# A change to a kernel

A Trainium2 kernel in Tile. Each change is traced through the code before it is run; then its result is given, and at the end why.

## The inputs

From the reference program:

~~~python
D_MODEL = 1024
BATCH = 1
SEQ = 1024
DEPTH = 1
DEC_BATCH = 8
DEC_SEQ = 1
PAST_LEN = 8192
PAGE_SIZE = 128
D_A = D_MODEL
CHUNK = 128
GW_A = 128
G_A = D_A // GW_A
D_B = D_MODEL
H_B = 16
BW_B = D_B // H_B
CONV_W = 4
C_RG = 8.0
EPS = 1e-6
SPLIT_SIZES = (D_A, D_A, D_A, D_B, D_B, D_MODEL, D_MODEL)
SPLIT_IDX = tuple(int(s) for s in np.cumsum(SPLIT_SIZES)[:-1])
D_IN = int(sum(SPLIT_SIZES))
kernel_name = "hybrid_gmlp_rglru_decoder_step"
_drawn_inputs = setup_inputs
def setup_inputs(seed: int = 0) -> dict:
    key = jax.random.key(seed)
    ks = jax.random.split(key, 24)
    f32 = jnp.float32
    n = lambda k, shape, s: jax.random.normal(k, shape, f32) * s
    a0 = jax.random.uniform(ks[19], (DEPTH, D_B), f32, 0.9, 0.999)
    p = a0 ** (1.0 / C_RG)
    lam = jnp.log(p) - jnp.log1p(-p)
    return {
        "x_prompt": n(ks[0], (BATCH, SEQ, D_MODEL), 1.0),
        "x_sample": n(ks[1], (DEC_BATCH, DEC_SEQ, D_MODEL), 1.0),
        "c_prompt": n(ks[2], (BATCH, D_MODEL), 1.0),
        "c_sample": n(ks[3], (DEC_BATCH, D_MODEL), 1.0),
        "state_rglru_h": n(ks[4], (DEPTH, DEC_BATCH, D_B), 0.5),
        "state_conv": n(ks[5], (DEPTH, DEC_BATCH, CONV_W - 1, D_B), 1.0),
        "w_ada": n(ks[6], (DEPTH, D_MODEL, 3 * D_MODEL), 0.5 * D_MODEL ** -0.5),
        "b_ada": n(ks[7], (DEPTH, 3 * D_MODEL), 0.01),
        "norm_g": 1.0 + n(ks[8], (DEPTH, D_MODEL), 0.05),
        "w_in": n(ks[9], (DEPTH, D_MODEL, D_IN), D_MODEL ** -0.5),
        "v_norm_g": 1.0 + n(ks[10], (DEPTH, D_A), 0.05),
        "w_s": n(ks[11], (DEPTH, G_A, CHUNK, CHUNK), CHUNK ** -0.5),
        "b_s": 1.0 + n(ks[12], (DEPTH, G_A, CHUNK), 0.1),
        "conv_w": n(ks[13], (DEPTH, CONV_W, D_B), CONV_W ** -0.5),
        "conv_b": n(ks[14], (DEPTH, D_B), 0.01),
        "w_rg_a": n(ks[15], (DEPTH, H_B, BW_B, BW_B), BW_B ** -0.5),
        "b_rg_a": n(ks[16], (DEPTH, D_B), 0.01),
        "w_rg_x": n(ks[17], (DEPTH, H_B, BW_B, BW_B), BW_B ** -0.5),
        "b_rg_x": n(ks[18], (DEPTH, D_B), 0.01),
        "lam": lam,
        "w_pa": n(ks[20], (DEPTH, D_A, D_MODEL), D_A ** -0.5),
        "w_pb": n(ks[21], (DEPTH, D_B, D_MODEL), D_B ** -0.5),
        "w_out": n(ks[22], (DEPTH, D_MODEL, D_MODEL), D_MODEL ** -0.5),
        "final_g": 1.0 + n(ks[23], (D_MODEL,), 0.05),
    }
def setup_inputs(seed=0):
    import zlib
    import numpy as np
    out = dict(_drawn_inputs(seed))
    spreads = {}
    factors = {'b_s': 4.782, 'b_rg_a': 31.678, 'b_rg_x': 8.0}
    for name, (base, spread) in spreads.items():
        noise = np.random.default_rng([zlib.crc32(name.encode()), seed]).standard_normal(out[name].shape)
        drawn = base * np.exp(spread * noise) if base else spread * noise
        out[name] = __import__('jax').numpy.asarray(drawn.astype(out[name].dtype))
    for name, factor in factors.items():
        out[name] = (out[name] * factor).astype(out[name].dtype)
    return out
~~~

## The kernel

This version passes the check below. Parts that the changes do not touch are left out, as marked.

~~~python
from contextlib import ExitStack
import concourse.bass as bass
import concourse.tile as tile
from concourse import mybir
from concourse.masks import make_identity
from concourse._compat import with_exitstack
F32 = mybir.dt.float32
F32R = mybir.dt.float32r
AF = mybir.ActivationFunctionType
ALU = mybir.AluOpType
P = 128
D = 1024
KT = D // P
NP = 1024
NS = 8
T = NP + NS
NT = NP // P
CH = T // 3
QW = T // 4
QP = NP // 4
HT = T // 2
HD = 512
NF = 2
EPS = 1e-6
EVAC_PRIO = 400
C_RG = 8.0
NSLOT = 36
O_U, O_V, O_GA, O_XB, O_GB, O_ZA, O_ZB = (i * D for i in range(7))
V_SH, V_SC, V_NG, V_CB, V_BE, V_BO, V_LAM, V_CW, V_END = 0, 8, 16, 24, 32, 40, 48, 56, 88
class InOrder:
    def __init__(self, tc, eng, on):
        self.tc, self.eng, self.on = tc, eng, on
    def __getattr__(self, name):
        f = getattr(self.eng, name)
        def call(*args, **kwargs):
            ins = f(*args, **kwargs)
            if self.on[0]:
                self.last = self.tc.keep_in_program_order(ins).ins
            return ins
        return call
@with_exitstack
# ... lines 42 to 75 left out
):
    nc = tc.nc
    in_order = [False]
    V, A, TE = (InOrder(tc, e, in_order) for e in (nc.vector, nc.scalar, nc.tensor))
    G, S = (InOrder(tc, e, in_order) for e in (nc.gpsimd, nc.sync))
    const = ctx.enter_context(tc.tile_pool(name="const", bufs=1))
    slots = ctx.enter_context(tc.tile_pool(name="slots", bufs=NSLOT))
    sml = ctx.enter_context(tc.tile_pool(name="sml", bufs=2))
    psp = [None]
    drm = ctx.enter_context(tc.tile_pool(name="drm", bufs=1, space=bass.MemoryType.DRAM))
    win = w_in[0]
    wada = w_ada[0]
    def ctile(shape, name, dt=F32):
        return const.tile(shape, dt, tag=name, name=name)
    def slot(name, shape=None, dt=F32):
        t = slots.tile([P, T], dt, tag="s", name=name)
        if shape is None:
            return t[:, 0:T]
        n = 1
        for d in shape[1:]:
            n *= d
        v = t[:, 0:n]
        if len(shape) == 3:
            v = v.rearrange("p (a b) -> p a b", a=shape[1])
        elif len(shape) == 4:
            v = v.rearrange("p (a b c) -> p a b c", a=shape[1], b=shape[2])
        return v
    def bank(name):
        if pairs_of_banks[0]:
            return pair_bank(name)[:, 0, :]
        return psp[0].tile([P, HD], F32, tag="ps", name=name)
    def pair_bank(name):
        return psp[0].tile([P, 2, HD], F32, tag="pp", name=name)
    phase = ExitStack()
    ctx.push(phase)
    pairs_of_banks = [False]
    aux, wst = [None], [None]
    def new_phase(bufs=8):
        phase.close()
        pairs_of_banks[0] = bufs == 4
        psp[0] = phase.enter_context(
            tc.tile_pool(
                name="psp", bufs=bufs, space=bass.MemoryType.PSUM, reuse_waits="tile"
            )
        )
        for pool, name in ((wst, "wst"), (aux, "aux")):
            pool[0] = phase.enter_context(tc.tile_pool(name=name, bufs=4, reuse_waits="tile"))
    new_phase()
    def half_tile(name):
        return aux[0].tile([P, HT], F32, tag="fk", name=name, bufs=5 if pairs_of_banks[0] else 3)
    def tok8(tt):
        return tt // 2 * QW + tt % 2 * P
    def tok(tt):
        return (tt % 4) // 2 * QW + tt % 2 * P
    def split(hi, lo, src):
        A.activation(hi, src, AF.Copy)
        V.tensor_tensor(lo, src, hi.bitcast(F32), ALU.subtract)
    last_w = [None]
    def load_raw(name, shape, parts):
        raw = wst[0].tile(shape, F32, tag="raw", name=f"raw_{name}", bufs=4)
        for dst, src in parts(raw):
            last_w[0] = S.dma_start(out=dst, in_=src).ins
        return raw
    def load_split(name, shape, parts):
        raw = load_raw(name, shape, parts)
        hi = wst[0].tile(shape, F32R, tag="wf", name=f"hi_{name}", bufs=4)
        lo = wst[0].tile(shape, F32R, tag="wf", name=f"lo_{name}", bufs=4)
        split(hi[:], lo[:], raw[:])
        return hi, lo
    def load_w(name, w2d, col):
        return load_split(
            name,
            [P, KT, P],
            lambda r: [(r[:], w2d[:, col : col + P].rearrange("(k p) n -> p k n", p=P))],
        )
    def product(name, w, xs):
        hi, lo = w
        for c in range(3):
            ps = bank(f"ps_{name}_{c}")
            sl = slice(c * CH, (c + 1) * CH)
            n = 0
            for k in range(KT):
                xh, xl = xs[k]
                for lhs, rhs in ((hi, xh), (hi, xl), (lo, xh)):
                    TE.matmul(
                        ps[:, :CH], lhs[:, k, :], rhs[:, sl], start=(n == 0), stop=(n == 3 * KT - 1)
                    )
                    n += 1
            yield ps[:, :CH], sl
    ident = ctile([P, P], "ident")
    make_identity(nc, ident)
    nhalf = ctile([P, 2], "nhalf")
    G.memset(nhalf, -0.5)
    wup = bank("wup")
    def warm(n):
        for _ in range(n):
            TE.matmul(wup[:, 0:P], ident, ident, start=True, stop=True)
    pre_act = ctile([P, 2], "pre_act")
    A.activation(pre_act, nhalf, AF.Silu)
    def inv_rms(name, ss, rows, n):
        ms = sml.tile([P, 8], F32, tag="ms", name=f"ms_{name}", bufs=4)
        rs = sml.tile([P, 8], F32, tag="rs", name=f"rs_{name}", bufs=4)
        V.tensor_scalar(ms[:rows, :n], ss, 1.0 / D, EPS, ALU.mult, ALU.add)
        G.tensor_tensor(
            rs[:rows, :n], ms[:rows, :n], nhalf[:rows, 0:1].broadcast_to([rows, n]), ALU.pow
        )
        return rs[:rows, :n]
    crow = sml.tile([72, P], F32, tag="rows", name="crow")
    nc.sync.dma_start(out=crow[0:64, :], in_=c_sample.rearrange("b (k p) -> (b k) p", p=P))
    nc.sync.dma_start(out=crow[64:72, :], in_=c_prompt.rearrange("b (k p) -> (b k) p", p=P))
    def ada_parts(kt, half):
        rows = wada[half * HD : (half + 1) * HD]
        return lambda r: [
            (
                r[:, :, j * P : (j + 1) * P],
                rows[:, j * D + kt * P : j * D + (kt + 1) * P].rearrange("(k p) n -> p k n", p=P),
            )
            for j in range(2)
        ]
    def ada_raw(kt):
        out = []
        for q in range(2):
            if kt < 8:
                raw = slot(f"raw_ada{kt}_{q}", [P, 4, 2 * P])
            else:
                raw = wst[0].tile([P, 4, 2 * P], F32, tag="raw", name=f"raw_ada{kt}_{q}", bufs=4)
            for dst, src in ada_parts(kt, q)(raw):
                last_w[0] = nc.sync.dma_start(out=dst, in_=src).ins
            out.append(raw)
        return out
    adas = {}
    def ada_hi(kt, q):
        hi = wst[0].tile([P, 4, 2 * P], F32R, tag="wf", name=f"hi_ada{kt}_{q}", bufs=4)
        A.activation(hi[:], adar[kt][q][:], AF.Copy)
        adas[kt, q] = [hi]
    def ada_lo(kt, q):
        lo = wst[0].tile([P, 4, 2 * P], F32R, tag="wf", name=f"lo_ada{kt}_{q}", bufs=4)
        V.tensor_tensor(lo[:], adar[kt][q][:], adas[kt, q][0][:].bitcast(F32), ALU.subtract)
        adas[kt, q].append(lo)
    def ada_split(kt, q):
        ada_hi(kt, q)
        ada_lo(kt, q)
    in_order[0] = True
    A.activation(crow, crow, AF.Silu)
    scp = ctile([P, KT, 42], "scp", F32R)
    scf = ctile([P, KT, 10], "scf")
    G.memset(scp[:].bitcast(F32), 0.0)
    psc = bank("psc")
    TE.transpose(psc[:, 0:72], crow, ident[0:72, 0:72])
    pscv = psc[:, 0:72].rearrange("p (b k) -> p k b", b=9)
    V.tensor_copy(scf[:, :, 0:9], pscv)
    A.activation(scp[:, :, 0:9], pscv, AF.Copy)
    V.tensor_tensor(scp[:, :, 32:41], pscv, scp[:, :, 0:9].bitcast(F32), ALU.subtract)
    warm(3)
    junk = ctile([P, D], "junk", mybir.dt.bfloat16)
    def x_src(tt):
        return x_prompt[0, tt * P : (tt + 1) * P, :] if tt < NT else x_sample[:, 0, :]
    xts = {}
    def x_load(tt):
        if tt in (6, 7):
            xt = aux[0].tile([P, D], F32, tag="x", name=f"x{tt}", bufs=2)
        else:
            xt = slot(f"x{tt}", [P, D])[0 : P if tt < NT else NS]
        xts[tt] = xt
        last_w[0] = nc.sync.dma_start(out=xt, in_=x_src(tt)).ins
    xrs = {}
    def x_sq(tt):
        rows = P if tt < NT else NS
        ss = xrs[tt] = sml.tile([P, 1], F32, tag="ssx", name=f"ssx{tt}", bufs=4)[:rows]
        A.activation(junk[:rows], xts[tt], AF.Square, accum_out=ss)
    def x_ms(tt):
        xrs[tt] = inv_rms(f"x{tt}", xrs[tt], P if tt < NT else NS, 1)
    def x_rms(tt):
        x_sq(tt)
        x_ms(tt)
    def x_scale(tt, eng):
        eng.tensor_scalar(xts[tt], xts[tt], xrs[tt], None, ALU.mult)
    vec = ctile([P, V_END], "vec")
    def vec_load(eng, parts):
        a = parts[0][0]
        e = parts[-1][0] + parts[-1][1].shape[0] // P
        vrow = sml.tile([e - a, P], F32, tag="rows", name=f"vrow{a}")
        for off, src in parts:
            if isinstance(src, tuple):
                c0 = src[2]
                with tc.issue_after(last_w[0]):
                    for q in range(2):
                        eng.dma_start(
                            out=vrow[off - a : off - a + KT, 64 * q : 64 * q + 64],
                            in_=src[q].rearrange("(k p) -> k p", p=P)[:, c0 : c0 + 64],
                        )
                continue
            n = src.shape[0] // P
            if eng is not G:
                with tc.issue_after(last_w[0]):
                    eng.dma_start(
                        out=vrow[off - a : off - a + n, :], in_=src.rearrange("(k p) -> k p", p=P)
                    )
                continue
            eng.dma_start(
                out=vrow[off - a : off - a + n, :], in_=src.rearrange("(k p) -> k p", p=P)
            )
        return vrow, a, e
    def vec_fin(vrow, a, e):
        ps = bank(f"vec{a}")
        TE.transpose(ps[:, 0 : e - a], vrow, ident[0 : e - a, 0 : e - a])
        A.activation(vec[:, a:e], ps[:, 0 : e - a], AF.Copy)
    vl0 = vec_load(G, [(V_SH, b_ada[0, 0 : 2 * D]), (V_NG, norm_g[0])])
    adar = {0: ada_raw(0)}
    x_load(0)
    wvr = {}
    def wv_raw(kt):
        raw = wvr[kt] = wst[0].tile([P, 2, HD], F32, tag="raw", name=f"raw_wv{kt}", bufs=4)
        for half in range(2):
            c0 = O_V + half * HD
            last_w[0] = nc.sync.dma_start(
                out=raw[:, half], in_=win[kt * P : (kt + 1) * P, c0 : c0 + HD]
            ).ins
    wv_raw(0)
    x_load(1)
# ... lines 296 to 316 left out
    def ada_full(kt, q):
        if q == 0:
            adaps[kt] = bank(f"ada{kt}")
        for k in range(4):
            TE.matmul(
                adaps[kt][0:9, 0 : 2 * P],
                scf[:, 4 * q + k, 0:9],
                adar[kt][q][:, k, :],
                start=(q == 0 and k == 0),
                stop=(q == 1 and k == 3),
            )
    ats = {}
    def ada_at(kt):
        ps = adaps[kt]
        at = ats[kt] = sml.tile([9, 2, P], F32, tag="at", name=f"at{kt}", bufs=1)
        atv = at[:].rearrange("p j n -> p (j n)")
        if kt < NF:
            A.activation(atv, ps[0:9, 0 : 2 * P], AF.Copy)
        else:
            A.activation(atv, ps[32:41, 0 : 2 * P], AF.Copy)
            V.tensor_tensor(atv, ps[0:9, 0 : 2 * P], atv, ALU.add)
    def ada_ss(kt):
        ps, at = adaps[kt], ats[kt]
        p2 = ps[:, 2 * P : HD]
        for j in range(2):
            TE.transpose(p2[:, 16 * j : 16 * j + 9], at[:, j, :], ident[0:9, 0:9])
        V.tensor_scalar(sv[:, kt, :], p2[:, 0:9], vec[:, V_SH + kt : V_SH + kt + 1], None, ALU.add)
        V.tensor_scalar(
            av[:, kt, :],
            p2[:, 16:25],
            sc1[:, kt : kt + 1],
            vec[:, V_NG + kt : V_NG + kt + 1],
            ALU.add,
            ALU.mult,
        )
    h = {}
    def make_ht(kt, t0, n):
        ps = bank(f"ht{kt}_{t0}")
        for j in range(n):
            TE.transpose(ps[:, j * P : (j + 1) * P], xts[t0 + j][:, kt * P : (kt + 1) * P], ident)
        return ps, kt, t0, n
    def h_tile(kt, half):
        if (kt, half) not in h:
            h[kt, half] = slots.tile([P, 2, HT], F32R, tag="s", name=f"h{kt}_{half}")
        return h[kt, half]
    def runs(t0, n):
        if n == 4 and t0 % 4 == 0:
            return [(0, n)]
        out, a = [], t0
        while a < t0 + n:
            b = min(t0 + n, a // 2 * 2 + 2)
            out.append((a - t0, b - a))
            a = b
        return out
    def put_h(ps, kt, t0, n, mid=None, *args):
        a8, s8 = av[:, kt, 8:9], sv[:, kt, 8:9]
        hf = sml.tile([P, HD], F32, tag="hf", name=f"hf{kt}_{t0}", bufs=1)[:, 0 : n * P]
# ... lines 374 to 393 left out
    def make_h(kt, t0, n):
        put_h(*make_ht(kt, t0, n))
    def make_hs():
        ps = bank("hts")
        for kt in range(KT):
            TE.transpose(
                ps[:, kt * NS : (kt + 1) * NS],
                xts[NT][:, kt * P : (kt + 1) * P],
                ident[0:NS, 0:NS],
            )
        pq = ps[:, 0 : KT * NS].rearrange("p (k b) -> p k b", k=KT)
        V.tensor_tensor(pq, pq, av[:, :, 0:8], ALU.mult)
        V.tensor_tensor(pq, pq, sv[:, :, 0:8], ALU.add)
# ... lines 407 to 421 left out
    def wv_hi(kt, half):
        t = slot(f"wv{kt}_{half}", [P, 2, HD], F32R)
        wv[kt, half] = (t[:, 0], t[:, 1])
        return t[:, 0], wvr[kt][:, half]
    def wv_lo(kt, half):
        hi, lo = wv[kt, half]
        V.tensor_tensor(lo, wvr[kt][:, half], hi.bitcast(F32), ALU.subtract)
    def wv_split(kt, half):
        A.activation(*wv_hi(kt, half), AF.Copy)
        wv_lo(kt, half)
    def tok_mm(ps, xhl, whl, k, rows, c0, sl, passes=(0, 1, 2)):
        xh, xl = xhl
        wh, wl = whl
        for j in passes:
            a, b = ((xh, wh), (xh, wl), (xl, wh))[j]
            TE.matmul(
                ps[0:rows, 0 : sl.stop - sl.start],
                a[:, c0 : c0 + rows],
                b[:, sl],
                start=(k == 0 and j == 0),
                stop=(k == KT - 1 and j == 2),
            )
    def packed_mm(ps, pk, whl, k, sl):
        for j, b in enumerate(whl):
            TE.matmul(
                ps[0:41, 0 : sl.stop - sl.start],
                pk[:, k, 0:41],
                b[:, sl],
                start=(k == 0 and j == 0),
                stop=(k == KT - 1 and j == 1),
            )
    def unpack(dst, ps, n):
        A.activation(dst, ps[32 : 32 + n, :], AF.Copy)
        V.tensor_tensor(dst, ps[0:n, :], dst, ALU.add)
    h0s = slice(0, HD)
    vps = {}
    def v_mm(kt, tts, half):
        for tt in tts:
            if (tt, half) not in vps:
                vps[tt, half] = bank(f"v{tt}_{half}")
        for j in range(3):
            for tt in tts:
                ht = h[kt, tt // 4]
                hx = (ht[:, 0], ht[:, 1])
                tok_mm(vps[tt, half], hx, wv[kt, half], kt, P, tok(tt), h0s, (j,))
    ada_full(0, 0)
    vec_fin(*vl0)
    V.tensor_scalar(sc1, vec[:, V_SC : V_SC + KT], 1.0, None, ALU.add)
    ada_full(0, 1)
    x_rms(0)
# ... lines 472 to 563 left out
    vl1 = vec_load(
        nc.sync,
        [
            (V_CB, conv_b[0]),
            (V_BE, (b_rg_a[0], b_rg_x[0], 0)),
            (V_BO, (b_rg_x[0], b_rg_a[0], 64)),
            (V_LAM, lam[0]),
            (V_CW, conv_w[0].rearrange("w d -> (w d)")),
        ],
    )
    vec_fin(*vl1)
    ssv = ctile([P, NT, 2], "ssv")
    vd = drm.tile([NP, D], F32, tag="vd", name="vd")
    def v_evac(tt, half, ps):
        st = half_tile(f"vst{tt}_{half}")[:, 0:HD]
        V.tensor_copy(st, ps)
        A.activation(junk[:, 0:HD], ps, AF.Square, accum_out=ssv[:, tt, half : half + 1])
        nc.sync.dma_start(out=vd[tt * P : (tt + 1) * P, half * HD : (half + 1) * HD], in_=st)
    vsr = slot("vsr", [P, D])[0:NS]
    def v_tile(tt, half):
        ps = bank(f"v{tt}_{half}")
        for k in range(KT):
            if tt < NT:
                ht = h[k, tt // 4]
                tok_mm(ps, (ht[:, 0], ht[:, 1]), wv[k, half], k, P, tok(tt), h0s)
            else:
                packed_mm(ps, hsp, wv[k, half], k, h0s)
        if tt < NT:
            v_evac(tt, half, ps)
        else:
            unpack(vsr[:, half * HD : (half + 1) * HD], ps, NS)
    for tt in range(3):
        v_evac(tt, 0, vps[tt, 0])
# ... lines 597 to 600 left out
    for tt in range(3):
        v_evac(tt, 1, vps[tt, 1])
    for tt in range(4, 8):
        v_evac(tt, 0, vps[tt, 0])
    v_tile(4, 1)
    for k0 in range(0, KT, 4):
        ps = bank(f"ht3_{k0}")
        for j in range(4):
            c0 = (k0 + j) * P
            TE.transpose(ps[:, j * P : (j + 1) * P], xts[3][:, c0 : c0 + P], ident)
        for j in range(4):
            put_h(ps[:, j * P : (j + 1) * P], k0 + j, 3, 1)
    x_load(8)
    x_rms(8)
    x_scale(8, G)
    v_tile(5, 1)
    v_tile(3, 0)
    make_hs()
    v_tile(6, 1)
    v_tile(8, 0)
    v_tile(8, 1)
    vss = ctile([P, 1], "vss")
    A.activation(junk[:NS], vsr, AF.Square, accum_out=vss[:NS])
    rvs = inv_rms("vs", vss[:NS], NS, 1)
    vgb = slot("vgb", [P, D])[0:NS]
    with tc.issue_after(last_w[0]):
        nc.sync.dma_start(out=vgb, in_=v_norm_g[0].partition_broadcast(NS))
    V.scalar_tensor_tensor(vsr, vsr, rvs, vgb, ALU.mult, ALU.mult)
    nc.sync.dma_start(out=chunk_v_sample[0, :, 0, :], in_=vsr)
    vst = ctile([P, KT, NS], "vst")
    vgc = ctile([P, KT], "vgc")
    w00 = ctile([P, KT], "w00")
    def spatial_consts():
        ones1 = sml.tile([1, P], F32, tag="rows", name="ones1")
        G.memset(ones1, 1.0)
        vgr = sml.tile([KT, P], F32, tag="rows", name="vgr")
        w0r = sml.tile([1, KT], F32, tag="w0r", name="w0r", bufs=1)
        with tc.issue_after(last_w[0]):
            nc.sync.dma_start(out=vgr, in_=v_norm_g[0].rearrange("(k p) -> k p", p=P))
            nc.sync.dma_start(out=w0r, in_=w_s[0, :, 0, 0:1].rearrange("g o -> o g"))
        pst = bank("pst")
        TE.matmul(pst[:, 80 : 80 + KT], ones1, w0r, start=True, stop=True)
        for k in range(KT):
            TE.transpose(
                pst[:, k * NS : (k + 1) * NS], vsr[0:NS, k * P : (k + 1) * P], ident[0:NS, 0:NS]
            )
        TE.transpose(pst[:, 64 : 64 + KT], vgr, ident[0:KT, 0:KT])
        A.activation(w00, pst[:, 80 : 80 + KT], AF.Copy)
        A.activation(vst, pst[:, 0:64].rearrange("p (k b) -> p k b", k=KT), AF.Copy)
        A.activation(vgc, pst[:, 64 : 64 + KT], AF.Copy)
    HF = {}
    def x_forms(kp):
        a11, a21 = h[kp, 0], h[kp, 1]
        a12, a22 = h[kp + 4, 0], h[kp + 4, 1]
        f1 = slots.tile([P, 2, HT], F32, tag="s", name=f"f1_{kp}")
        f2 = slots.tile([P, 2, HT], F32, tag="s", name=f"f2_{kp}")
        f3 = slots.tile([P, 2, HT], F32, tag="s", name=f"f3_{kp}")
        for dst, a in ((f1[:, 1], a21), (f2[:, 1], a22), (f1[:, 0], a11), (f2[:, 0], a12)):
            G.tensor_tensor(dst, a[:, 0].bitcast(F32), a[:, 1].bitcast(F32), ALU.add)
        def form(name, src):
            t = slots.tile([P, 2, HT], F32R, tag="s", name=f"{name}_{kp}")
            split(t[:, 0], t[:, 1], src)
            HF[name, kp] = t
        V.tensor_tensor(f3[:, 0], f1[:, 1], f2[:, 1], ALU.add)
        form("S1", f3[:, 0])
        V.tensor_tensor(f3[:, 1], f3[:, 0], f1[:, 0], ALU.subtract)
        form("S2", f3[:, 1])
        V.tensor_tensor(f1[:, 1], f1[:, 0], f1[:, 1], ALU.subtract)
        form("S3", f1[:, 1])
        V.tensor_tensor(f2[:, 0], f2[:, 0], f3[:, 1], ALU.subtract)
        form("S4", f2[:, 0])
        HF["A11", kp], HF["A12", kp], HF["A22", kp] = a11, a12, a22
# ... lines 673 to 675 left out
    def spill(tag):
        return [drm.tile([P, T], F32, tag=f"{tag}{m}", name=f"{tag}{m}") for m in range(KT)]
    yad, ybd, zad, zbd, mbd = (spill(n) for n in ("yad", "ybd", "zad", "zbd", "mbd"))
    ofm = ctile([P, 20, KT], "ofm")
    def q4(t):
        return t[:, 0:T].rearrange("p (q x) -> p q x", q=4)
    FORMS = ("p1", "p6", "p5", "p2", "p7", "p3", "p4")
    XOF = {"p1": "A11", "p6": "S2", "p5": "S1", "p2": "A12", "p7": "S3", "p3": "S4", "p4": "A22"}
# ... lines 684 to 689 left out
    def load_unit(u):
        kind, m = u
        out = []
        for j, off in enumerate(pairs[kind]):
            raw = wst[0].tile([P, 2, HD], F32, tag="raw", name=f"raw_{kind}{m}_{j}", bufs=4)
            c0 = off + m * P
            last_w[0] = S.dma_start(
                out=raw[:].rearrange("p a (k n) -> p (a k) n", n=P),
                in_=win[:, c0 : c0 + P].rearrange("(k p) n -> p k n", p=P),
            ).ins
            out.append(raw)
        wr[u] = out
    def sums(u, f):
        rx, ry = wr[u][0:2]
        first = u == units[0]
        if f == ("p4" if first else "p6"):
            t = wst[0].tile([P, 2, HD], F32, tag="wt", name=f"wt_{u[0]}{u[1]}", bufs=1)
# ... lines 707 to 718 left out
    def prep(u, f):
# ... lines 720 to 729 left out
        w = wst[0].tile([P, 2, HD], F32R, tag="wf", name=f"wf_{u[0]}{u[1]}{f}", bufs=3)
# ... lines 731 to 750 left out
    def h2(t):
        return t.rearrange("p (c x) -> p c x", c=2)
    FIRST = ("p1", "p4", "p2", "p6", "p5", "p7", "p3")
# ... lines 754 to 756 left out
    def ahead(n, step):
        if n < len(stages):
            step(*stages[n])
# ... lines 760 to 766 left out
        def copy_out(key, src):
            t[key] = half_tile(f"{key}_{name}")
            A.activation(h2(t[key][:]), src, AF.Copy)
# ... lines 770 to 804 left out
    def use_g(m):
        def use(which, half, src):
            sl = slice(half * HT, (half + 1) * HT)
            if which == "x":
                d = h2(t3s[m][:, sl])
                V.tensor_tensor(d, src, d, ALU.mult)
            else:
                if half == 1:
                    t1s[m] = slot(f"t1_{m}")
                return t1s[m][:, sl]
        return use
    def silu(t):
        A.activation(t, t, AF.Silu)
    def z_store(out, half, d):
        S.dma_start(out=out[:, half * HT : (half + 1) * HT], in_=d[:])
    def z_late(m, step):
        if step == 0:
            z_x(m, 0, zxs.pop(m))
            return
        for half, d in zys[m][step - 1 : step]:
            A.activation(d[:], d[:], AF.Sigmoid)
            later.append(lambda half=half, d=d: z_store(zbd[m], half, d))
    def use_z(m):
        zys[m] = []
        def use(which, half, src):
            if which == "y":
                zys[m].append((half, src))
                return src[:]
            if half == 0:
                zxs[m] = src
            else:
                z_x(m, 1, src)
        return use
    def z_x(m, half, src):
        d = half_tile(f"za{m}_{half}")
        A.activation(h2(d[:]), src, AF.Sigmoid)
        later.append(lambda: z_store(zad[m], half, d))
# ... lines 842 to 864 left out
    def v_load(g):
        vg = slot(f"vg{g}", [P, NT, P])
        S.dma_start(
            out=vg,
            in_=vd[:, g * P : (g + 1) * P].rearrange("(n p) c -> p n c", p=P),
        )
        wsr = aux[0].tile([P, 2, P], F32, tag="c1", name=f"wsr{g}", bufs=2)
        S.dma_start(out=wsr[:, 0], in_=w_s[0, g])
        S.dma_start(out=wsr[:, 1], in_=b_s[0, g].partition_broadcast(P))
        vn[g] = {"v": vg, "w": wsr}
    def v_mask(g):
        wsr = vn[g]["w"]
        G.affine_select(
            out=wsr[:, 0],
            in_=wsr[:, 0],
            pattern=[[-1, P]],
            compare_op=ALU.is_ge,
            fill=0.0,
            base=0,
            channel_multiplier=1,
        )
    def v_scale(g):
        vg = vn[g]["v"]
        vf = vg
        V.tensor_tensor(
            vf,
            vf,
            rsv[:].rearrange("p (j o) -> p j o", o=1).broadcast_to([P, NT, P]),
            ALU.mult,
        )
    def v_hi(g):
        vnh = slot(f"vnh{g}", [P, NT, P], F32R)
        A.activation(vnh, vn[g]["v"], AF.Copy)
        vn[g]["h"] = vnh
    def v_lo(g):
        vg, vnh = vn[g]["v"], vn[g]["h"]
        vnl = vn[g]["l"] = slot(f"vnl{g}", [P, NT, P], F32R)
        V.tensor_tensor(vnl, vg, vnh.bitcast(F32), ALU.subtract)
    def v_wst(g):
        wsr = vn[g]["w"]
        ps = pair_bank(f"wst{g}")
        TE.transpose(ps[:, 0, 0:P], wsr[:, 0], ident)
        def fin():
            wsb = aux[0].tile([P, 2, P], F32R, tag="c2", name=f"wsb{g}", bufs=1)
            split(wsb[:, 0], wsb[:, 1], ps[:, 0, 0:P])
            vn[g]["b"] = wsb
        later.append(fin)
    def sp_mm(g, pr):
# ... lines 913 to 928 left out
        def fin():
            if pr == 0:
                t3s[g] = slot(f"t3_{g}")
            t3 = t3s[g]
            pv = ps[:].rearrange("p b (j a t) -> p b j a t", j=2, a=2)
            tv = q4(t3)[:, 2 * pr : 2 * pr + 2, 0:QP].rearrange("p b (j t) -> p b j t", j=2)
            for b in range(2):
                bv = bsb.rearrange("p (o t) -> p o t", o=1).broadcast_to([P, 2, P])
                V.scalar_tensor_tensor(
                    tv[:, b], pv[:, b, :, 1, :], vgc[:, g : g + 1], bv, ALU.mult, ALU.add
                )
                V.scalar_tensor_tensor(
                    tv[:, b], pv[:, b, :, 0, :], vgc[:, g : g + 1], tv[:, b], ALU.mult, ALU.add
                )
            if pr == 0:
                V.scalar_tensor_tensor(
                    q4(t3)[:, :, QP:QW],
                    vst[:, g, :].rearrange("p (q x) -> p q x", q=4),
                    w00[:, g : g + 1],
                    bsb[:, 0:1].rearrange("p (o t) -> p o t", o=1).broadcast_to([P, 4, 2]),
                    ALU.mult,
                    ALU.add,
                )
        later.append(fin)
    def y_a(g):
        V.tensor_tensor(t3s[g][:], t3s[g][:], t1s[g][:], ALU.mult)
        later.append(lambda: S.dma_start(out=yad[g], in_=t3s[g]))
    def col(off, i):
        return vec[:, off + i : off + i + 1]
    crg = ctile([P, KT], "crg")
    ncrg = ctile([P, KT], "ncrg")
    pre = ctile([P, KT, NS], "pre")
    sth = ctile([P, 256], "sth")
    h0v = sth[:, 0:64].rearrange("p (b k) -> p k b", b=NS)
    def do_rgconsts(_, w):
        strow = sml.tile([64, P], F32, tag="rows", name="strow")
        srow = [sml.tile([96, P], F32, tag="rows", name=f"srow{j}") for j in range(2)]
        scv = state_conv[0].rearrange("b w (k p) -> (b w k) p", p=P)
        with tc.issue_after(last_w[0]):
            nc.sync.dma_start(
                out=strow, in_=state_rglru_h[0].rearrange("b (k p) -> (b k) p", p=P)
            )
            for j in range(2):
                nc.sync.dma_start(out=srow[j], in_=scv[j * 96 : (j + 1) * 96, :])
            nc.sync.dma_start(out=conv_sample[0, :, 0:2, :], in_=state_conv[0, :, 1:3, :])
        pss = bank("pss")
        TE.transpose(pss[:, 0:64], strow, ident[0:64, 0:64])
        for j in range(2):
            TE.transpose(pss[:, 64 + 96 * j : 160 + 96 * j], srow[j], ident[0:96, 0:96])
        A.activation(sth, pss[:, 0:256], AF.Copy)
        stv = sth[:, 64:256].rearrange("p (b w k) -> p w k b", b=NS, w=3)
        for i in range(KT):
            V.tensor_scalar(
                pre[:, i, :], stv[:, 0, i, :], col(V_CW, i), col(V_CB, i), ALU.mult, ALU.add
            )
            for k in (1, 2):
                V.scalar_tensor_tensor(
                    pre[:, i, :],
                    stv[:, k, i, :],
                    col(V_CW + 8 * k, i),
                    pre[:, i, :],
                    ALU.mult,
                    ALU.add,
                )
        lamv = vec[:, V_LAM : V_LAM + KT]
        le = ctile([P, KT], "le")
        A.activation(le, lamv, AF.Abs)
        A.activation(le, le, AF.Exp, scale=-1.0)
        l1 = ctile([P, KT], "l1")
        V.tensor_scalar(l1, le, 2.0, None, ALU.add)
        V.reciprocal(l1, l1)
        V.tensor_tensor(l1, l1, le, ALU.mult)
        l2 = ctile([P, KT], "l2")
        V.tensor_tensor(l2, l1, l1, ALU.mult)
        l3 = ctile([P, KT], "l3")
        V.tensor_scalar(l3, l2, 1.0 / 15, 1.0 / 13, ALU.mult, ALU.add)
        for n in (11, 9, 7, 5, 3, 1):
            V.tensor_tensor(l3, l3, l2, ALU.mult)
            V.tensor_scalar(l3, l3, 1.0 / n, None, ALU.add)
        V.tensor_tensor(l3, l3, l1, ALU.mult)
        V.tensor_scalar(l3, l3, 2.0, None, ALU.mult)
        V.tensor_scalar(l2, lamv, -1.0, 0.0, ALU.mult, ALU.max)
        V.tensor_tensor(l3, l3, l2, ALU.add)
        V.tensor_scalar(crg, l3, C_RG, None, ALU.mult)
        V.tensor_scalar(ncrg, l3, -C_RG, None, ALU.mult)
    rgw = {}
    def load_rg(i):
        t = rgw[i] = aux[0].tile([P, 4, 64], F32, tag="c1", name=f"rgw{i}", bufs=2)
        for wr_, order in ((w_rg_a, (0, 3)), (w_rg_x, (1, 2))):
            for hd, c in enumerate(order):
                for r in (0, 64):
                    S.dma_start(out=t[r : r + 64, c, :], in_=wr_[0, 2 * i + hd])
    def rg_split(i):
        bdt = aux[0].tile([P, 2, 2 * P], F32R, tag="c3", name=f"bdt{i}", bufs=1)
        split(bdt[:, 0], bdt[:, 1], rgw[i][:].rearrange("p c j -> p (c j)"))
        rgw[i] = [bdt[:, j].rearrange("p (g n) -> p g n", g=2) for j in range(2)]
    def conv(i, half, taps):
        if half == 0 and taps[0] == 0:
            conv_out[i] = [slot(f"xc{i}")]
        xx, xc = xbs[i], conv_out[i][0]
        c0 = half * HD
        d = xc[:, c0 : c0 + HD]
        for k in taps:
            x = xx[:, c0 + k : c0 + k + HD]
            if k == 0:
                A.activation(d, x, AF.Identity, bias=col(V_CB, i), scale=col(V_CW, i))
            else:
                V.scalar_tensor_tensor(d, x, col(V_CW + 8 * k, i), d, ALU.mult, ALU.add)
    def conv_s(i):
        xx, xc = xbs[i], conv_out[i][0]
        V.scalar_tensor_tensor(
            xc[:, NP:T], ofm[:, 12:20, i], col(V_CW + 24, i), pre[:, i, :], ALU.mult, ALU.add
        )
        V.tensor_copy(ofm[:, 1:4, i], xx[:, NP : NP + 3])
    def conv_split(i, hd):
        xc = conv_out[i][0]
        xt = slot(f"x{'eo'[hd]}{i}", dt=F32R)
        conv_out[i].append(xt)
        r, q = (slice(0, 64), slice(64, P))[:: 1 - 2 * hd]
        A.activation(xt[r], xc[r], AF.Copy)
        V.tensor_tensor(xt[q], xc[r], xt[r].bitcast(F32), ALU.subtract)
    gates = {}
    def gate(i, hd, c):
        xt = conv_out[i][1 + hd]
        if i not in gates:
            gates[i] = (slot(f"r{i}"), slot(f"ig{i}"))
        ps = pair_bank(f"rg{i}_{hd}_{c}")
        for b in range(2):
            c0 = (2 * c + b) * QW
            for j, wb in enumerate(rgw[i]):
                TE.matmul(
                    ps[:, b, 0:QW],
                    wb[:, hd, :],
                    xt[:, c0 : c0 + QW],
                    start=(j == 0),
                    stop=(j == 1),
                )
        def fin():
            to = slice(64 * hd, 64 * hd + 64)
            for g in range(2):
                rows = slice(64 * (g ^ hd), 64 * (g ^ hd) + 64)
                A.activation(
                    h2(gates[i][g][to, c * HT : (c + 1) * HT]),
                    ps[rows, :, 0:QW],
                    AF.Sigmoid,
                    bias=vec[rows, (V_BE, V_BO)[hd] + i : (V_BE, V_BO)[hd] + i + 1],
                )
        later.append(fin)
# ... lines 1077 to 1086 left out
        elif step == "exp":
            A.activation(r, r, AF.Exp, scale=ncrg[:, i : i + 1])
        elif step == "sq":
            sq = scan_out[i, "sq"] = slot(f"sq{i}")
            A.activation(sq, r, AF.Square)
        elif step == "mul":
            sq = scan_out[i, "sq"]
            V.scalar_tensor_tensor(th[:], sq[:], 1.0, th[:], ALU.add, ALU.mult)
        elif step == "sqrt":
            A.activation(th, th, AF.Sqrt)
        elif step == "gin":
            V.tensor_tensor(ig[:], th[:], ig[:], ALU.mult)
        elif step == "scan":
            V.tensor_tensor_scan(th[:, 0:NP], r[:, 0:NP], ig[:, 0:NP], 0.0, ALU.mult, ALU.add)
        elif step == "end":
            V.tensor_tensor(th[:, NP:T], r[:, NP:T], h0v[:, i, :], ALU.mult)
            V.tensor_tensor(th[:, NP:T], th[:, NP:T], ig[:, NP:T], ALU.add)
            V.tensor_copy(ofm[:, 0:1, i], th[:, NP - 1 : NP])
            V.tensor_copy(ofm[:, 4:12, i], th[:, NP:T])
    def y_rnn(i):
        gr, th = scan_out[i, "g"], scan_out[i]
        g4 = q4(gr)
        V.tensor_tensor(
            g4[:, :, 0:QP], g4[:, :, 0:QP], th[:, 0:NP].rearrange("p (q x) -> p q x", q=4), ALU.mult
        )
        V.tensor_tensor(
            g4[:, :, QP:QW], g4[:, :, QP:QW], th[:, NP:T].rearrange("p (q x) -> p q x", q=4), ALU.mult
        )
        later.append(lambda: S.dma_start(out=ybd[i], in_=gr))
    def do_states(_, w):
        pso = [bank(f"pso{j}") for j in range(2)]
        orow = [sml.tile([96, P], F32, tag="rows", name=f"orow{j}") for j in range(2)]
        ofv = ofm[:].rearrange("p q k -> p (q k)")
        for j, (a, n) in enumerate(((0, 96), (96, 64))):
            TE.transpose(pso[j][0:n, 0:P], ofv[:, a : a + n], ident)
            A.activation(orow[j][0:n, :], pso[j][0:n, 0:P], AF.Copy)
        for dst, a, n in (
            (h_prompt[0].rearrange("b (k p) -> (b k) p", p=P), 0, 8),
            (conv_prompt[0, 0].rearrange("w (k p) -> (w k) p", p=P), 8, 24),
            (h_sample[0].rearrange("b (k p) -> (b k) p", p=P), 32, 64),
        ):
            nc.sync.dma_start(out=dst, in_=orow[0][a : a + n, :])
        for b in range(NS):
            nc.sync.dma_start(
                out=conv_sample[0, b, 2].rearrange("(k p) -> k p", p=P),
                in_=orow[1][b * 8 : b * 8 + 8, :],
            )
    pg = []
    gts = {}
    def do_gate(k, w):
        if k == 0:
            pg.extend((bank("pg0"), bank("pg1")))
        for j, wj in enumerate(w):
            for half in range(2):
                TE.matmul(
                    pg[half][0:41, :],
                    scp[:, k, 0:41],
                    wj[:, half * HD : (half + 1) * HD],
                    start=(k == 0 and j == 0),
                    stop=(k == KT - 1 and j == 1),
                )
        if k == KT - 1:
            gsm = gts["s"] = slot("gsm", [P, D])[0:9]
            gbc = gts["p"] = slot("gbc", [P, D])
            grow = drm.tile([1, D], F32, tag="grow", name="grow")
            nc.sync.dma_start(out=gbc[0:9], in_=b_ada[0, 2 * D : 3 * D].partition_broadcast(9))
            for half in range(2):
                sl = slice(half * HD, (half + 1) * HD)
                unpack(gsm[:, sl], pg[half], 9)
            V.tensor_tensor(gsm, gsm, gbc[0:9], ALU.add)
            nc.sync.dma_start(out=grow, in_=gsm[8:9])
            nc.sync.dma_start(out=gbc, in_=grow[0].partition_broadcast(P))
    def y_load(name, src, out, k):
        yr = slot(f"{name}r{k}")
        S.dma_start(out=yr, in_=src[k])
        out.append(yr)
    def y_split(name, out, k):
        yh, yl = slot(f"{name}h{k}", dt=F32R), slot(f"{name}l{k}", dt=F32R)
        split(yh, yl, out[k])
        out[k] = (yh, yl)
    def do_pb(m, w):
        sb = slot(f"sb{m}")
        with tc.issue_after(last_w[0]):
            nc.sync.dma_start(out=sb, in_=zbd[m])
        for ps, sl in product(f"pb{m}", w, yb):
            V.tensor_tensor(sb[:, sl], ps, sb[:, sl], ALU.mult)
        nc.sync.dma_start(out=mbd[m], in_=sb)
    def do_pa(m, w):
        sa, mb = slot(f"sa{m}"), slot(f"mb{m}")
        with tc.issue_after(last_w[0]):
            nc.sync.dma_start(out=sa, in_=zad[m])
            nc.sync.dma_start(out=mb, in_=mbd[m])
        mh, ml = slot(f"mgh{m}", dt=F32R), slot(f"mgl{m}", dt=F32R)
        for ps, sl in product(f"pa{m}", w, ya):
# ... lines 1181 to 1194 left out
    def fetch_load():
        if not todo:
            return
        kind, i = todo.pop(0)
        if kind == "gate":
            raw = load_raw(
                f"gate{i}", [P, D], lambda r: [(r[:], wada[i * P : (i + 1) * P, 2 * D : 3 * D])]
            )
        else:
            w2d, off = wsrc[kind]
            raw = load_raw(
                f"{kind}{i}",
                [P, KT, P],
                lambda r: [
                    (r[:], w2d[:, i * P : (i + 1) * P].rearrange("(k p) n -> p k n", p=P))
                ],
            )
        loaded.append((kind, i, raw))
    def fetch_split():
        if not loaded:
            return
        kind, i, raw = loaded.pop(0)
        if kind == "gate":
            hi, lo = (slot(f"gw{i}_{j}", [P, D], F32R) for j in range(2))
        elif kind == "pb" and i < 2:
            hi, lo = (slot(f"pb{i}_{j}", [P, KT, P], F32R) for j in range(2))
        else:
            hi, lo = (
                wst[0].tile([P, KT, P], F32R, tag="wf", name=f"{kind}{i}_{j}", bufs=4) for j in range(2)
            )
        split(hi[:], lo[:], raw[:])
        ready[kind, i] = (hi, lo)
    new_phase(bufs=4)
    load_unit(units[0])
    v_tile(7, 1)
    for kp in range(3):
        x_forms(kp)
    for n in range(4):
        ahead(n, sums)
    for n in range(2):
        ahead(n, prep)
    v_tile(3, 1)
    spatial_consts()
    do_rgconsts(0, None)
    x_forms(3)
    ssv1 = ctile([P, NT], "ssv1")
    V.tensor_tensor(ssv1, ssv[:, :, 0], ssv[:, :, 1], ALU.add)
    rsv = ctile([P, NT], "rsv")
    V.tensor_copy(rsv, inv_rms("v", ssv1[:], P, NT))
    load_rg(0)
    def do(f, *args):
        return lambda: f(*args)
    def plan(i, n):
        def at(t, f, *args):
            side.setdefault(n + t, []).append(do(f, *args))
        z = 14 if i else 7
        at(5, conv, i, 0, (0, 1))
        at(6, conv, i, 0, (2, 3))
        at(6, rg_split, i)
        at(7, conv, i, 1, (0, 1, 2))
        at(8, conv, i, 1, (3,))
        at(8, conv_s, i)
        at(8, conv_split, i, 0)
        at(10, gate, i, 0, 0)
        at(9, conv_split, i, 1)
        at(11, gate, i, 0, 1)
        at(12, gate, i, 1, 0)
        at(13, gate, i, 1, 1)
        side.setdefault(n + 15 + 2 * (i == 0), []).append(lambda: silu(scan_out[i, "g"]))
        if i > 0:
            spatial(i - 1, n + 7, {1: 6}.get(i, 0))
            side.setdefault(n + 15, []).append(lambda: silu(t1s[i - 1]))
            at(17, y_a, i - 1)
        steps = ("tanh", "in", "exp", "sq", "mul", "sqrt", "gin", "scan", "end")
        when = (14, 15, 16, 17, 18, 18, 19, 20, 22) if i else (14, 15, 15, 16, 16, 16, 17, 18, 19)
        for t, step in zip(when, steps):
# ... lines 1271 to 1276 left out
    def spatial(g, n, late=0):
        def at(t, f, *args):
            side.setdefault(n + t + late, []).append(do(f, *args))
        at(-9, v_load, g)
        at(-7, v_mask, g)
        at(-7, v_wst, g)
        at(-7, v_scale, g)
        at(-7, v_hi, g)
        at(-6, v_lo, g)
        at(-4, sp_mm, g, 0)
        at(-3, sp_mm, g, 1)
# ... lines 1288 to 1292 left out
    for k in range(KT):
        side.setdefault(start + k // 2, []).append(do(y_load, "yb", ybd, yb, k))
        side.setdefault(start + 3 + k // 2, []).append(do(y_split, "yb", yb, k))
    side.setdefault(start + 1, []).extend([do(fetch_load), do(fetch_load)])
    for n in (4, 5):
        side.setdefault(start + n, []).insert(0, do(fetch_split))
# ... lines 1299 to 1315 left out
    def wo_load(k):
        raw = load_raw(f"wo{k}", [P, D], lambda r: [(r[:], w_out[0][k * P : (k + 1) * P, :])])
        hi, lo = slot(f"woh{k}", [P, D], F32R), slot(f"wol{k}", [P, D], F32R)
        split(hi[:], lo[:], raw[:])
        wo[k] = (hi, lo)
    acts = {"pa": do_pa, "pb": do_pb, "gate": do_gate}
    for kind, i in ops:
# ... lines 1323 to 1325 left out
        if (kind, i) == ("pb", 1):
            do_states(0, None)
        if kind == "pb" and i > 1:
            for k in {2: (0,), 3: (1,), 4: (2,), 5: (3,), 6: (4, 5), 7: (6, 7)}[i]:
                y_load("ya", yad, ya, k)
                y_split("ya", ya, k)
        if (kind, i) == ("pa", KT - 1):
            for k in range(2):
                wo_load(k)
        acts[kind](i, ready.pop((kind, i), None))
    gbc, gsm = gts["p"], gts["s"]
    for k in range(2, KT):
        wo_load(k)
    fgb = slot("fgb", [P, D])
    with tc.issue_after(last_w[0]):
        nc.sync.dma_start(out=fgb, in_=final_g.partition_broadcast(P))
    def y_dst(tt):
        return y_prompt[0, tt * P : (tt + 1) * P, :] if tt < NT else y_sample[:, 0, :]
    def halves(step):
        return [slice(c, c + step) for c in range(0, D, step)]
    xr, ssq = {}, {}
    def residual(tt, ps, sl, n):
        rows = P if tt < NT else NS
        if tt not in xr:
            xr[tt] = aux[0].tile([P, D], F32, tag="xr", name=f"xr{tt}", bufs=3)[0:rows]
            with tc.issue_after(last_w[0]):
                nc.sync.dma_start(out=xr[tt], in_=x_src(tt))
            ssq[tt] = sml.tile([P, 4], F32, tag="sso", name=f"sso{tt}", bufs=4)
        ss = ssq[tt][0:rows]
        x = xr[tt][:, sl]
        if tt < NT:
            V.tensor_tensor(ps, ps, gbc[:, sl], ALU.mult)
            V.tensor_tensor(x, ps, x, ALU.add)
        else:
            w = sl.stop - sl.start
            tmp = slot(f"os_{sl.start}", [P, HD])[0:NS, 0:w]
            unpack(tmp, ps, NS)
            V.tensor_tensor(tmp, tmp, gsm[0:NS, sl], ALU.mult)
            V.tensor_tensor(x, tmp, x, ALU.add)
        A.activation(junk[0:rows, sl], x, AF.Square, accum_out=ss[:, n : n + 1])
        if n == 0:
            V.tensor_scalar(ss[:, 3:4], ss[:, 0:1], D * EPS, None, ALU.add)
        if sl.stop < D:
            if n > 0:
                V.tensor_tensor(ss[:, 3:4], ss[:, 3:4], ss[:, n : n + 1], ALU.add)
        else:
            ms = sml.tile([P, 1], F32, tag="ms", name=f"ms_o{tt}", bufs=4)[0:rows]
            rs = sml.tile([P, 1], F32, tag="rs", name=f"rs_o{tt}", bufs=4)[0:rows]
            V.tensor_scalar(ms, ss[:, n : n + 1], ss[:, 3:4], 1.0 / D, ALU.add, ALU.mult)
            G.tensor_tensor(rs, ms, nhalf[:rows, 0:1], ALU.pow)
            ssq[tt] = rs
        V.tensor_tensor(x, x, fgb[0:rows, sl], ALU.mult)
    def finish(tt):
        rs = ssq[tt]
        c = 640
        V.tensor_scalar(xr[tt][:, 0:c], xr[tt][:, 0:c], rs, None, ALU.mult)
        A.activation(xr[tt][:, c:D], xr[tt][:, c:D], AF.Copy, scale=rs)
        for sl in (slice(0, c), slice(c, D)) if tt < NT else (slice(0, D),):
            nc.sync.dma_start(out=y_dst(tt)[:, sl], in_=xr[tt][:, sl])
    first = [(tt, half) for tt in range(4) for half in range(2)]
    po = {q: bank(f"o{q[0]}_{q[1]}") for q in first}
    hs = halves(HD)
    for k in range(2):
        for tt, half in first:
            tok_mm(po[tt, half], mg[k], wo[k], k, P, tok8(tt), hs[half])
    for tt, half in first:
# ... lines 1392 to 1400 left out
    for tt, n, sl in work:
# ... lines 1402 to 1410 left out
_INS = [
# ... lines 1412 to 1415 left out
_OUTS = [
# ... lines 1417 to 1419 left out
def kernel(**inputs):
# ... lines 1421 to 1425 left out
    for name in _INS:
        a = np.ascontiguousarray(inputs[name])
        arrays[f"in_{name}_dram"] = a
        args.append(
            nc.dram_tensor(
# ... lines 1431 to 1433 left out
    for i, shape in enumerate(_OUTS):
        args.append(nc.dram_tensor(f"out_{i}_dram", shape, F32, kind="ExternalOutput").ap())
    with tile.TileContext(nc) as tc:
        tile_hybrid_step(tc, *args)
    r = run_bass_kernel_spmd(nc, [arrays], core_ids=[0])
    return tuple(r.results[0][f"out_{i}_dram"] for i in range(len(_OUTS)))
~~~

## The check

Each version is built for the chip and then run in the instruction-level simulator with its race detector on. The run must end, and the outputs must be finite and agree with the reference within bounds. A version can fail by a data race, a semaphore race, a deadlock, NaN or inf, wrong values, a read of memory that it has not written, or a refusal by the build. The simulator fills memory that was never written with NaN and refuses most reads of bytes that still belong to an earlier tile. Tile gives a tile its slot at its first write; tiles of one tag take their slots in the order in which the code first writes them, while other ready work may be reordered; a deadlock over slots is found when the kernel is built.

## Change 1, to the kernel above

~~~diff
--- before.py
+++ after.py
@@ -180,7 +180,7 @@
             rs[:rows, :n], ms[:rows, :n], nhalf[:rows, 0:1].broadcast_to([rows, n]), ALU.pow
         )
         return rs[:rows, :n]
-    crow = sml.tile([72, P], F32, tag="rows", name="crow")
+    crow = sml.tile([72, P], F32, tag="rows", name="crow", bufs=5)
     nc.sync.dma_start(out=crow[0:64, :], in_=c_sample.rearrange("b (k p) -> (b k) p", p=P))
     nc.sync.dma_start(out=crow[64:72, :], in_=c_prompt.rearrange("b (k p) -> (b k) p", p=P))
     def ada_parts(kt, half):
@@ -237,7 +237,11 @@
         else:
             xt = slot(f"x{tt}", [P, D])[0 : P if tt < NT else NS]
         xts[tt] = xt
-        last_w[0] = nc.sync.dma_start(out=xt, in_=x_src(tt)).ins
+        if tt in (6, 7):
+            with tc.issue_after(last_w[0]):
+                last_w[0] = nc.sync.dma_start(out=xt, in_=x_src(tt)).ins
+        else:
+            last_w[0] = nc.sync.dma_start(out=xt, in_=x_src(tt)).ins
     xrs = {}
     def x_sq(tt):
         rows = P if tt < NT else NS
@@ -254,7 +258,7 @@
     def vec_load(eng, parts):
         a = parts[0][0]
         e = parts[-1][0] + parts[-1][1].shape[0] // P
-        vrow = sml.tile([e - a, P], F32, tag="rows", name=f"vrow{a}")
+        vrow = sml.tile([e - a, P], F32, tag="rows", name=f"vrow{a}", bufs=5)
         for off, src in parts:
             if isinstance(src, tuple):
                 c0 = src[2]
@@ -631,9 +635,9 @@
     vgc = ctile([P, KT], "vgc")
     w00 = ctile([P, KT], "w00")
     def spatial_consts():
-        ones1 = sml.tile([1, P], F32, tag="rows", name="ones1")
+        ones1 = sml.tile([1, P], F32, tag="rows", name="ones1", bufs=5)
         G.memset(ones1, 1.0)
-        vgr = sml.tile([KT, P], F32, tag="rows", name="vgr")
+        vgr = sml.tile([KT, P], F32, tag="rows", name="vgr", bufs=5)
         w0r = sml.tile([1, KT], F32, tag="w0r", name="w0r", bufs=1)
         with tc.issue_after(last_w[0]):
             nc.sync.dma_start(out=vgr, in_=v_norm_g[0].rearrange("(k p) -> k p", p=P))
@@ -960,9 +964,10 @@
     pre = ctile([P, KT, NS], "pre")
     sth = ctile([P, 256], "sth")
     h0v = sth[:, 0:64].rearrange("p (b k) -> p k b", b=NS)
-    def do_rgconsts(_, w):
-        strow = sml.tile([64, P], F32, tag="rows", name="strow")
-        srow = [sml.tile([96, P], F32, tag="rows", name=f"srow{j}") for j in range(2)]
+    rgrows = []
+    def load_rgconsts():
+        strow = sml.tile([64, P], F32, tag="rows", name="strow", bufs=5)
+        srow = [sml.tile([96, P], F32, tag="rows", name=f"srow{j}", bufs=5) for j in range(2)]
         scv = state_conv[0].rearrange("b w (k p) -> (b w k) p", p=P)
         with tc.issue_after(last_w[0]):
             nc.sync.dma_start(
@@ -971,25 +976,25 @@
             for j in range(2):
                 nc.sync.dma_start(out=srow[j], in_=scv[j * 96 : (j + 1) * 96, :])
             nc.sync.dma_start(out=conv_sample[0, :, 0:2, :], in_=state_conv[0, :, 1:3, :])
+        rgrows.extend([strow, srow])
+    def do_rgconsts():
+        strow, srow = rgrows
         pss = bank("pss")
         TE.transpose(pss[:, 0:64], strow, ident[0:64, 0:64])
         for j in range(2):
             TE.transpose(pss[:, 64 + 96 * j : 160 + 96 * j], srow[j], ident[0:96, 0:96])
         A.activation(sth, pss[:, 0:256], AF.Copy)
         stv = sth[:, 64:256].rearrange("p (b w k) -> p w k b", b=NS, w=3)
-        for i in range(KT):
-            V.tensor_scalar(
-                pre[:, i, :], stv[:, 0, i, :], col(V_CW, i), col(V_CB, i), ALU.mult, ALU.add
+        def taps(off):
+            return (
+                vec[:, off : off + KT].rearrange("p (k o) -> p k o", o=1).broadcast_to([P, KT, NS])
             )
-            for k in (1, 2):
-                V.scalar_tensor_tensor(
-                    pre[:, i, :],
-                    stv[:, k, i, :],
-                    col(V_CW + 8 * k, i),
-                    pre[:, i, :],
-                    ALU.mult,
-                    ALU.add,
-                )
+        V.tensor_tensor(pre, stv[:, 0], taps(V_CW), ALU.mult)
+        for k in (1, 2):
+            V.tensor_tensor(stv[:, k], stv[:, k], taps(V_CW + 8 * k), ALU.mult)
+        V.tensor_tensor(pre, pre, taps(V_CB), ALU.add)
+        for k in (1, 2):
+            V.tensor_tensor(pre, pre, stv[:, k], ALU.add)
         lamv = vec[:, V_LAM : V_LAM + KT]
         le = ctile([P, KT], "le")
         A.activation(le, lamv, AF.Abs)
@@ -1115,7 +1120,7 @@
         later.append(lambda: S.dma_start(out=ybd[i], in_=gr))
     def do_states(_, w):
         pso = [bank(f"pso{j}") for j in range(2)]
-        orow = [sml.tile([96, P], F32, tag="rows", name=f"orow{j}") for j in range(2)]
+        orow = [sml.tile([96, P], F32, tag="rows", name=f"orow{j}", bufs=5) for j in range(2)]
         ofv = ofm[:].rearrange("p q k -> p (q k)")
         for j, (a, n) in enumerate(((0, 96), (96, 64))):
             TE.transpose(pso[j][0:n, 0:P], ofv[:, a : a + n], ident)
@@ -1224,6 +1229,7 @@
             )
         split(hi[:], lo[:], raw[:])
         ready[kind, i] = (hi, lo)
+    load_rgconsts()
     new_phase(bufs=4)
     load_unit(units[0])
     v_tile(7, 1)
@@ -1234,9 +1240,9 @@
     for n in range(2):
         ahead(n, prep)
     v_tile(3, 1)
+    x_forms(3)
     spatial_consts()
-    do_rgconsts(0, None)
-    x_forms(3)
+    do_rgconsts()
     ssv1 = ctile([P, NT], "ssv1")
     V.tensor_tensor(ssv1, ssv[:, :, 0], ssv[:, :, 1], ALU.add)
     rsv = ctile([P, NT], "rsv")
~~~

### Trace

1. Hunks in order.
 - `crow`: `bufs=5` on tag "rows" of pool `sml`.
 - `x_load`: for tiles 6 and 7 the SP load is wrapped in `tc.issue_after(last_w[0])`.
 - `vec_load`: `vrow` gets `bufs=5`.
 - `spatial_consts`: `ones1` and `vgr` get `bufs=5`.
 - `do_rgconsts` is split: `load_rgconsts` makes `strow`, `srow0`, `srow1` (`bufs=5`) and issues four DMAs; the rest keeps bank `pss` and computes `pre` by whole-tile tensor_tensor, overwriting `sth` columns 64 to 255.
 - `do_states`: `orow` gets `bufs=5`.
 - `load_rgconsts()` is called before `new_phase(bufs=4)`.
 - `x_forms(3)` moves ahead of `spatial_consts()`; the call becomes `do_rgconsts()`.

2. Tag "rows", first writes in code order: `crow`, `vrow0`, `vrow24`, `strow`, `srow0`, `srow1`, `ones1`, `vgr`, `orow0`, `orow1`. With five slots the first eight take 0, 1, 2, 3, 4, 0, 1, 2, and `orow0` and `orow1` come after them. `srow1` waits for `crow`, last read by the `psc` transpose. `ones1` waits for `vrow0`, read by `vec_fin(*vl0)`; `vgr` for `vrow24`, read by `vec_fin(*vl1)`; both readers precede in the code. `orow0` and `orow1` take slots of earlier rows, whose readers, the `pst` matmul and transposes and the `pss` transposes, precede in the code. Could a reader sit behind the waiter? The `pss` transposes come in `do_rgconsts()`, after `ones1` and `vgr` but before `orow`, and `ones1`/`vgr` need slots 1 and 2 only. No cycle. Every printed maker of the tag says 5, so no two counts clash on the printed lines.

3. Does `sml` survive `new_phase`? `phase.close()` closes only `psp`, `wst` and `aux`; `sml` is entered on `ctx`. `strow` and `srow` loaded before the call are still valid afterwards.

4. Space. The growth is 3 × 512 = 1536 bytes per partition, in a kernel that is nearly full, so a sum is worth trying. Slots: 36 × 1032 × 4 = 148608. `sml` after the change: rows 2560, ms 128, rs 128, ssx 16, at 1024, hf 2048, w0r 32, sso 64 = 6000. Printed const tiles: about 7156. `sv`, `av`, `sc1` and `hsp` are made in left-out lines; from their indexing they are perhaps 2 KB.
 Second phase: raw 16384, wt 4096, wf 12288, fk 5 × 2064 = 10320, c1 2048, c2 1024, c3 2048 = 48208. Sum about 211.9 thousand bytes against the roughly 208 KiB (212992) that the Trainium skill's SBUF page gives as usable. First phase: raw 16384, wf 16384, fk 6192, x 8192 = 47152, a little less. The room left is about 1 KB before small-tile padding, which takes a few hundred bytes. The sum has unseen terms, so it cannot be completed; the printed lines fit, thinly. This stays a residual risk.

5. `x_load(6)` and `x_load(7)`. The argument `last_w[0]` is evaluated before the new DMA, so the edge runs from an earlier SP load to this one. Can it close a cycle? It would need the earlier load to wait, through its slot, on something that needs x6 or x7. Tag "raw" is held by `wv_raw` tiles (`ada_raw` with kt < 8 uses `slot`), freed by `wv_hi` and `wv_lo`, which read `wvr` (`wv_lo` also `hi`) and write `wv` slots. Those read no x tile. The in-order chain on A and V could link them, but the call places lie in left-out lines. The printed lines show no cycle. The edge carries no data ordering, and Tile's own tracking still covers x6 and x7.

6. The split of `do_rgconsts`. `rgrows.extend([strow, srow])` gives a two-element list and `strow, srow = rgrows` unpacks it; `srow[j]` is a tile in a list of two. `load_rgconsts()` runs once, before `do_rgconsts()`. Its `last_w[0]` is set long before, and it is an SP load, so the edge applies to these SP DMAs. The transposes read `strow` (64 rows) and `srow[j]` (96 rows), all fully written by DMAs that Tile tracks. The conv_sample copy writes columns 0:2, while `do_states` writes index 2: disjoint.

7. The new arithmetic. `stv` is [P, 3, 8, 8], in w, k, b order; `stv[:, 0]` is [P, k, b], matching `pre` [P, KT, NS]. `taps(off)` makes [P, 8, 1] and broadcasts to [P, 8, 8], the same form `v_scale` uses for `rsv`, with step 0 innermost. `taps(V_CW + 8 * k)` covers vec columns 56+8k to 63+8k, equal to `col(V_CW + 8 * k, i)` for i = 0..7; k = 2 ends at column 79, and column 80 onward is tap 3, used by `conv_s`.
 For i = 0: s0·w0, then + cb, then + s1·w1, then + s2·w2. The old form was the same sum with the same order of additions. For i = 7 the columns are 63, 71, 79 and cb at 31. Correct.

8. Overwriting `stv[:, 1]` and `stv[:, 2]` in place: does anybody read `sth[:, 64:256]` later? The printed other reader is `h0v = sth[:, 0:64]`, in step "end". Output and input of the multiply are the same access pattern, so no partial overlap. All operands are fp32 in SBUF from partition 0, so no pair starts in different quadrants. The VectorE read-after-write chain on `pre` is tracked by Tile.

9. The move of `x_forms(3)`: it takes slots while `vsr` is still held, because the `pst` transposes that read `vsr` now come later. Does that exhaust the 36 slots? At `x_forms(2)`: h is 16, less h[0,1], h[1,1], h[2,1] as consumed = 13; S forms of two earlier passes 8; wv half 1 still needed by `v_tile(3, 1)` 8; `vsr` 1: total 30. With f1, f2, f3 and S1 to S3 it is 36; f1 is freed after the S3 split, so S4 gets its slot. Tight, but the same as before the change.
 After `x_forms(2)`: 13 + 12 + 8 + 1 = 34. `v_tile(3, 1)` frees 8 wv slots, giving 26. At `x_forms(3)`: h[3,1] freed gives 25; plus 3 temporaries and 4 forms = 32. `vsr` may stay; four remain free. `v_tile(3, 1)` comes earlier in the code and needs nothing from `x_forms(3)`. The suspected slot deadlock does not arise.

10. `spatial_consts` and PSUM: `pst` and `pss` take tag "pp" in the same order as before, with no bank taken by `x_forms`. `vst`, `vgc`, `w00` and `pre` are still written before the plans that read them. `HF` for kp = 3 exists only earlier than before. The first prep calls precede `x_forms(3)` in both versions; their bodies are partly left out (sums, prep).

11. Weighing. No race appears, since every new access is a Tile-tracked tile. No slot cycle is visible, and the values agree. The riskiest access is `srow1` taking slot 0 while older row tiles exist, closed by the `psc` transpose having read `crow` long before. The second is seven slots for `x_forms(3)` with `vsr` live, closed at 32 of 36. What remains is the incomplete SBUF sum of step 4, where 1536 more bytes could meet a refusal. The forecast is that the version passes.

Verdict before the run: it passes the check (chance of passing: 84 in 100).

### Result

The version passed the check.

## Why change 1 passed

A near version deadlocked:

~~~text
DeadlockException: Deadlock detected!
Tile wt_Z0_1756 (needed by I-1757, InstTensorTensor from kernel.py::36) is waiting for a slot of tag 'wt' of pool 'wst' (bufs=1); all of that tag's slots are held by wt_R0_1443.
Tile srow1_1324 (needed by I-1327, InstDMACopy from kernel.py::973) is waiting for a slot of tag 'rows' of pool 'sml' (bufs=2); all of that tag's slots are held by srow0_1323, strow_1322.
Tile wf_R0p6_1662 (needed by I-1663, InstActivation from kernel.py::36) is waiting for a slot of tag 'wf' of pool 'wst' (bufs=3); all of that tag's slots are held by wf_R0p1_1448, wf_R0p2_1633, wf_R0p4_1451.
[cut]
~~~

From that version to this one (the hunks that bear on the fault; 2 others are left out):

~~~diff
--- before.py
+++ after.py
@@ -181,5 +181,5 @@
         )
         return rs[:rows, :n]
-    crow = sml.tile([72, P], F32, tag="rows", name="crow")
+    crow = sml.tile([72, P], F32, tag="rows", name="crow", bufs=5)
     nc.sync.dma_start(out=crow[0:64, :], in_=c_sample.rearrange("b (k p) -> (b k) p", p=P))
     nc.sync.dma_start(out=crow[64:72, :], in_=c_prompt.rearrange("b (k p) -> (b k) p", p=P))
@@ -255,5 +259,5 @@
         a = parts[0][0]
         e = parts[-1][0] + parts[-1][1].shape[0] // P
-        vrow = sml.tile([e - a, P], F32, tag="rows", name=f"vrow{a}")
+        vrow = sml.tile([e - a, P], F32, tag="rows", name=f"vrow{a}", bufs=5)
         for off, src in parts:
             if isinstance(src, tuple):
@@ -632,7 +636,7 @@
     w00 = ctile([P, KT], "w00")
     def spatial_consts():
-        ones1 = sml.tile([1, P], F32, tag="rows", name="ones1")
+        ones1 = sml.tile([1, P], F32, tag="rows", name="ones1", bufs=5)
         G.memset(ones1, 1.0)
-        vgr = sml.tile([KT, P], F32, tag="rows", name="vgr")
+        vgr = sml.tile([KT, P], F32, tag="rows", name="vgr", bufs=5)
         w0r = sml.tile([1, KT], F32, tag="w0r", name="w0r", bufs=1)
         with tc.issue_after(last_w[0]):
@@ -963,6 +967,6 @@
     rgrows = []
     def load_rgconsts():
-        strow = sml.tile([64, P], F32, tag="rows", name="strow")
-        srow = [sml.tile([96, P], F32, tag="rows", name=f"srow{j}") for j in range(2)]
+        strow = sml.tile([64, P], F32, tag="rows", name="strow", bufs=5)
+        srow = [sml.tile([96, P], F32, tag="rows", name=f"srow{j}", bufs=5) for j in range(2)]
         scv = state_conv[0].rearrange("b w (k p) -> (b w k) p", p=P)
         with tc.issue_after(last_w[0]):
@@ -1120,5 +1121,5 @@
     def do_states(_, w):
         pso = [bank(f"pso{j}") for j in range(2)]
-        orow = [sml.tile([96, P], F32, tag="rows", name=f"orow{j}") for j in range(2)]
+        orow = [sml.tile([96, P], F32, tag="rows", name=f"orow{j}", bufs=5) for j in range(2)]
         ofv = ofm[:].rearrange("p q k -> p (q k)")
         for j, (a, n) in enumerate(((0, 96), (96, 64))):
@@ -1240,7 +1241,7 @@
         ahead(n, prep)
     v_tile(3, 1)
+    x_forms(3)
     spatial_consts()
     do_rgconsts()
-    x_forms(3)
     ssv1 = ctile([P, NT], "ssv1")
     V.tensor_tensor(ssv1, ssv[:, :, 0], ssv[:, :, 1], ALU.add)
~~~

The easiest place to break was tag "rows" of pool `sml`. `load_rgconsts()` issues three row loads before `new_phase(bufs=4)`, while the transposes that release those rows stay in `do_rgconsts()`, after `spatial_consts()`.

In the near version the tag has two slots. The message shows them held by `srow0_1323, strow_1322`, with `srow1_1324` waiting at its DMA. By the rule that tiles of one tag are first written in code order, `ones1` and `vgr` come after `srow1`. There `spatial_consts()` and `do_rgconsts()` also precede `x_forms(3)`. The `pst` matmul of `spatial_consts()` reads `ones1` and stands ahead of the `pss` transposes that would release `strow` and `srow0`: `srow1` waits for those transposes, and `ones1` waits behind `srow1`. Later matmuls likely stand behind that `pst` matmul, which would explain the stuck `wt_Z0_1756` and `wf_R0p6_1662`. The message does not print that chain.

What keeps this version right is `bufs=5` on every printed maker of the tag: `strow` and two `srow` rows fit beside two earlier rows, and `ones1` and `vgr` reuse slots whose readers, `psc` or `vec_fin`, come earlier. Even with a slot reused in another order, no row waits for a later reader. Moving `x_forms(3)` forward may help too; which hunk alone suffices was not run.

On a chip. No chip run of this version is shown, and a pass in the simulator leaves that open.

The trace in hindsight. Step 2 decided it: five slots let `strow`, both `srow` rows, `ones1` and `vgr` be written before the `pss` transposes. Its order of slots is consistent with the code up to `vgr`.

Step 9 holds: `HF["A11", kp], HF["A12", kp], HF["A22", kp] = a11, a12, a22` keeps three of four, so one per pass goes, and for kp = 2 that is h[2,1]. Only the first add of that pass reads it, so the count is 14 at the start of the pass and 13 well before the peak of 36. The later 34, 26 and 32 stand too.

Step 1 is too wide in "overwriting `sth` columns 64 to 255": only `stv[:, 1]` and `stv[:, 2]` are overwritten, as step 8 says, and the columns of `stv[:, 0]` are only read.

Steps 4 and 5 rested on left-out lines; the pass settles the space doubt and the deadlock doubt about `x_load`.

To carry over. When row loads are hoisted ahead of the transposes that release them, count the tag's slots against all tiles that are held at once before the first of those releases.
